# A change to a kernel

A Trainium2 kernel in raw Bass. Each change is traced through the code before it is run; then its result is given, and at the end why.

## The inputs

From the reference program:

~~~python
D_MODEL = 1024
BATCH = 1
SEQ = 512
DEPTH = 1
D_MIX = D_MODEL
D_A = D_MIX // 2
D_B = D_MIX - D_A
CHUNK = 128
H_A = 4
HD_A = D_A // H_A
H_B = 4
HD_B = D_B // H_B
CONV_W = 31
D_FF = 4 * D_MODEL
IN_COLS = 2 * D_A + 2 * D_B
EPS = 1e-6
HEAD_DIM = 64
DSA_HEADS = 8
DIFF_HEADS = 4
DIFF_DIM = 64
IDX_HEADS = 8
IDX_DIM = 64
TOPK_MAX = 256
D_FF_2 = 4 * D_MODEL
ROPE_THETA = 10000.0
Q_BLOCK = 128
NEG = -1e30
DSA_W = DSA_HEADS * HEAD_DIM
DIFF_W = DIFF_HEADS * 2 * DIFF_DIM
MIX_W = DSA_W + DIFF_W
IN_SIZES = (DSA_W, DSA_W, DSA_W,
            IDX_HEADS * IDX_DIM, IDX_DIM, IDX_HEADS,
            DIFF_W, DIFF_W, DIFF_W)
IN_COLS_2 = int(sum(IN_SIZES))
SPLIT_POINTS = tuple(int(v) for v in np.cumsum(IN_SIZES)[:-1])
f32 = jnp.float32
_drawn_inputs = setup_inputs
def setup_inputs(seed=0):
    out = dict(first_inputs(seed))
    for name, value in second_inputs(seed + 1).items():
        if name != "x":
            out[name + "_2"] = value
    return out
def setup_inputs(seed=0):
    import zlib
    import numpy as np
    out = dict(_drawn_inputs(seed))
    spreads = {}
    factors = {'sgu_ln_g': 9.54,
     'sgu_ln_b': 23.607,
     'conv_ln_b': 3.391,
     'g_post_mix_2': 3.989,
     'g_pre_mlp_2': 12.617,
     'g_post_mlp_2': 45.136,
     'g_diff_sub_2': 12.129,
     'lambda_q1_2': 43.528,
     'lambda_k1_2': 200.0,
     'lambda_q2_2': 2.781,
     'sgu_b': 3.059}
    for name, (base, spread) in spreads.items():
        noise = np.random.default_rng([zlib.crc32(name.encode()), seed]).standard_normal(out[name].shape)
        drawn = base * np.exp(spread * noise) if base else spread * noise
        out[name] = __import__('jax').numpy.asarray(drawn.astype(out[name].dtype))
    for name, factor in factors.items():
        out[name] = (out[name] * factor).astype(out[name].dtype)
    return out
~~~

## The kernel

This version passes the check below. Parts that the changes do not touch are left out, as marked.

~~~python
from contextlib import ExitStack
import math
import numpy as np
import concourse.bass as bass
from concourse import mybir
F32 = mybir.dt.float32
F32R = mybir.dt.float32r
ALU = mybir.AluOpType
ACT = mybir.ActivationFunctionType
P = 128
D = 1024
S = 512
KT = D // P
TB = S // P
# ... lines 15 to 19 left out
POOL_TAPS = 10
# ... lines 21 to 29 left out
ATT_SCALE = 64 ** -0.5
SLOTS = 4
WARM_MIDDLE, WARM_END = 4, 1
POOL_TILES = 2
# ... lines 34 to 59 left out
FILL_FROM = 21
# ... lines 61 to 65 left out
def pieces_at(n):
# ... lines 67 to 69 left out
    first = n - FILL_FROM + sum(d < n for d in doubled)
# ... lines 71 to 79 left out
for _name, _n in (("norm1", 8), ("norm2", 8), ("final", 8), ("pre_mix", 8), ("post_mix", 8),
                  ("pre_mlp", 8), ("post_mlp", 8), ("conv_b", 4), ("conv_g", 4), ("conv_lb", 4),
# ... lines 82 to 85 left out
ROW_LNG, ROW_LNB, ROW_BS, ROW_LAM = 0, S, 2 * S, 3 * S
NROWS = 3 * S + 4 * HD
def build(nc, a):
    ctx = ExitStack()
    with ctx:
# ... lines 91 to 95 left out
        def sb(name, shape, dt=F32):
            offset = place[0]
            place[0] += size(shape) + (-size(shape)) % 32
            return at(name, shape, dt, offset)
        def sem(name):
            return ctx.enter_context(nc.semaphore(name))
        x = sb("x", [P, KT, S])
        xh = sb("xh", [P, KT, S], F32R)
        xl = sb("xl", [P, KT, S], F32R)
        raw = [sb(f"raw{i}", [P, 1024]) for i in range(SLOTS)]
        wh = [sb(f"wh{i}", [P, 1024], F32R) for i in range(SLOTS)]
        wl = [sb(f"wl{i}", [P, 1024], F32R) for i in range(SLOTS)]
        uh_at = place[0]
        uh = sb("uh", [P, FH, S], F32R)
        ul_at = place[0]
        ul = sb("ul", [P, FH, S], F32R)
        ident = sb("ident", [P, P])
        ones = sb("ones", [P, P])
# ... lines 114 to 120 stand in the diff
        sq = [sb(f"sq{i}", [P, S]) for i in range(2)]
        diag = sb("diag", [P, TB, P])
        sd = sb("sd", [P, 8])
        rn = sb("rn", [P, 8])
        rn1 = sb("rn1", [P, TB])
        fgp = sb("fgp", [P, KT])
        tmp = [sb(f"tmp{i}", [P, S]) for i in range(4)]
        tmb = [sb(f"tmb{i}", [P, S]) for i in range(4)]
        ss2 = tmp[2]
        mvs = sb("mvs", [P, TB, 8])
        stats = sb("stats", [P, TB, 8])
        max8 = sb("max8", [P, 3, 8])
        wnat = sb("wnat", [P, TB, 32])
        soft = sb("soft", [P, 32])
        diff_gain = sb("diff_gain", [P, 1])
        nlam = sb("nlam", [P, 8])
# ... lines 137 to 139 left out
        vg = at("vg", [P, TB, 512], F32, uh_at + half + 8192)
# ... lines 141 to 152 left out
        va = at("va", [P, TB, 512], F32, ul_at)
        vd = at("vd", [P, TB, 512], F32, ul_at + 8192)
# ... lines 155 to 157 left out
        ym = at("ym", [P, KT, S], F32, uh_at + 8192)
        y = at("y", [P, KT, S], F32, behind)
        work = at("work", [P, TB, S], F32, behind)
# ... lines 161 to 167 left out
        relus = [sq[0], sq[1], tmb[2], tmp[3]]
        kept = [tmb[0], tmb[1], rb, ss]
        assert behind + 16384 <= nc.sbuf_usable_end, (behind + 16384, nc.sbuf_usable_end)
        bank = [ctx.enter_context(nc.psum_tensor(f"bank{i}", [P, S], F32)) for i in range(8)]
        NB = bank[7]
        xg_bank = [bank[4], bank[5]]
# ... lines 174 to 179 stand in the diff
        raw_loaded = [sem(f"raw_loaded{i}") for i in range(SLOTS)]
        high_ready, split_ready, chunk_done = sem("high_ready"), sem("split_ready"), sem("chunk_done")
        slot_open = sem("slot_open")
        half_high, half_split = sem("half_high"), sem("half_split")
        consts_ready, table_loaded, sguw_masked = sem("consts_ready"), sem("table_loaded"), sem("sguw_masked")
        sums_done, sd_ready, diag_ready, bc_done, bc_used = (
            sem("sums_done"), sem("sd_ready"), sem("diag_ready"), sem("bc_done"), sem("bc_used"))
        xh_ready, xl_ready, sq_ready, sq_added = sem("xh_ready"), sem("xl_ready"), sem("sq_ready"), sem("sq_added")
        xg_ready, x1_ready, part_done, conv_pool = sem("xg_ready"), sem("x1_ready"), sem("part_done"), sem("conv_pool")
        x1_kept, tap_ready, first_even_done = sem("x1_kept"), sem("tap_ready"), sem("first_even_done")
        evacuated, down_out = sem("evacuated"), sem("down_out")
        dve_chain = sem("dve_chain")
        sig_ready, glu_ready, conv_step = sem("sig_ready"), sem("glu_ready"), sem("conv_step")
        centered, cm_ready, head_sq, silu_ready = (
            sem("centered"), sem("cm_ready"), sem("head_sq"), sem("silu_ready"))
        u_ready, v_stats, v_std, v_factor, v_normed, v_gained, v_done = (
            sem("u_ready"), sem("v_stats"), sem("v_std"), sem("v_factor"), sem("v_normed"),
            sem("v_gained"), sem("v_done"))
        mixed, mix_used = sem("mixed"), sem("mix_used")
        mixa_high, mixa_low, mixb_high, mixb_low = (
            sem("mixa_high"), sem("mixa_low"), sem("mixb_high"), sem("mixb_low"))
        square_ready, uh_ready, ul_ready = sem("square_ready"), sem("uh_ready"), sem("ul_ready")
        natural_done, even_out_done = sem("natural_done"), sem("even_out_done")
        gain_ready, second_mean, lam_dots, x3_ready = (
            sem("gain_ready"), sem("second_mean"), sem("lam_dots"), sem("x3_ready"))
        tables_scaled, rope_step, rope_ready = sem("tables_scaled"), sem("rope_step"), sem("rope_ready")
        rope_moved = [sem("rope_moved_even"), sem("rope_moved_odd")]
        ki_ready, ki_moved, wi_transposed, wnat_ready = (
            sem("ki_ready"), sem("ki_moved"), sem("wi_transposed"), sem("wnat_ready"))
        logit_done, relu_out, score_step, top_step = (
            sem("logit_done"), sem("relu_out"), sem("score_step"), sem("top_step"))
        scores_done, shifted, exp_done, probs_ready, turned, pT_ready, pv_done, o_kept = (
# ... lines 212 to 219 stand in the diff
        @block.sync
        def _(sp):
            stream = a["wstream"]
            for k in range(KT):
                for c in {0: (0,), 2: (1,)}.get(k, ()):
                    sp.dma_start(raw[c][:], stream[c]).then_inc(raw_loaded[c], 16)
                sp.dma_start(x[:, k], a["xT"][k]).then_inc(x_loaded[k], 16)
            for c in (2, 3):
                sp.dma_start(raw[c][:], stream[c]).then_inc(raw_loaded[c], 16)
            with sp.Fori(1, CHUNKS // SLOTS) as i:
                for c in range(SLOTS):
                    sp.wait_ge(split_ready, i * SLOTS + (c - SLOTS + 1))
                    sp.dma_start(raw[c][:], stream[bass.ds(i * SLOTS + c, 1), :, :].rearrange("a p n -> (a p) n")
                                 ).then_inc(raw_loaded[c], 16)
            for n in range(CHUNKS // SLOTS * SLOTS, CHUNKS):
                sp.wait_ge(split_ready, n - SLOTS + 1)
# ... lines 236 to 242 stand in the diff
                    sp.wait_ge(pool_result, 2 * j + 2)
                    sp.dma_start(a["out"][vector_tiles + j], x[:, vector_tiles + j]).then_inc(stored, 16)
            sp.wait_ge(stored, 16 * KT)
        @block.gpsimd
        def _(pool):
            nc.gpsimd.memset(ident[:], 0.0).then_inc(consts_ready, 1)
# ... lines 249 to 251 left out
            nc.gpsimd.affine_select(out=ident[:], in_=ident[:], compare_op=ALU.not_equal, fill=1.0, base=0,
# ... lines 253 to 257 left out
            nc.gpsimd.memset(ones[:], 1.0).then_inc(consts_ready, 1)
            nc.gpsimd.memset(inv[:, 0:1], 1.0 / D).then_inc(consts_ready, 1)
            nc.gpsimd.memset(inv[:, 1:2], 1.0 / P).then_inc(consts_ready, 1)
            nc.gpsimd.memset(eps[:], EPS).then_inc(consts_ready, 1)
            nc.gpsimd.memset(gpad[:, :, 0:PAD], 0.0).then_inc(consts_ready, 1)
            def high(c):
                nc.gpsimd.tensor_scalar(wh[c][:], raw[c][:], 1.0, 1.0, ALU.mult, ALU.mult).then_inc(high_ready, 1)
# ... lines 265 to 268 left out
            for i in range(2):
                half_chunk = slice(512 * i, 512 * i + 512)
                nc.gpsimd.tensor_scalar(wh[0][:, half_chunk], raw[0][:, half_chunk], 1.0, 1.0, ALU.mult, ALU.mult
# ... lines 272 to 301 left out
            def glu(j):
                pool.wait_ge(sig_ready, j + 1)
                pool.wait_ge(glu_ready, j)
                nc.gpsimd.tensor_tensor(gpad[:, j, PAD:], gpad[:, j, PAD:], tmb[j][:], ALU.mult).then_inc(glu_ready, 1)
# ... lines 306 to 310 left out
            def conv_taps(n):
                for t in range(pool_taps[0], pool_taps[0] + n):
# ... lines 313 to 316 left out
                    elif t > 1:
                        pool.wait_ge(conv_pool, t)
                    nc.gpsimd.tensor_scalar(out[:], src, w, None, ALU.mult).then_inc(conv_pool if t == 0 else tap_ready, 1)
                    if t:
                        pool.wait_ge(tap_ready, t)
                        pool.wait_ge(conv_pool, t)
                        nc.gpsimd.tensor_tensor(conv_p[:], conv_p[:], ss[:], ALU.add).then_inc(conv_pool, 1)
                pool_taps[0] += n
            def v_shift():
                for t in range(TB):
                    pool.wait_ge(v_gained, t + 1)
                    nc.gpsimd.tensor_tensor(vg[:, t], vg[:, t], rows[:, ROW_LNB:ROW_LNB + S], ALU.add
# ... lines 329 to 341 left out
            split_rounds(C_FF1 // SLOTS, last_round)
            for n in range(last_round * SLOTS, last_round * SLOTS + SLOTS):
                split_chunk(n)
                if n == C_OUT2 + 3:
                    for h in range(DIFF_HEADS):
                        pool.wait_ge(xh_ready, 3 * KT + h + 1)
# ... lines 348 to 358 stand in the diff
            pool.wait_ge(bc_used, 15)
            for j in range(POOL_TILES):
                k = KT - POOL_TILES + j
                nc.gpsimd.tensor_tensor(y[:, k], y[:, k], rb[:], ALU.mult).then_inc(pool_result, 1)
                pool.wait_ge(pool_result, 2 * j + 1)
                nc.gpsimd.tensor_tensor(x[:, k], x[:, k], y[:, k], ALU.add).then_inc(pool_result, 1)
        @block.tensor
        def _(pe):
            mm = nc.tensor.matmul
            def three(out, wh_, wl_, mh, ml, start, stop):
                mm(out, wh_, mh, start=start, stop=False)
                mm(out, wh_, ml, start=False, stop=False)
                return mm(out, wl_, mh, start=False, stop=stop)
            def chunk_transposed(s, out, mh, ml, operand=None, tiles0=0, start=True, stop=True, hooks={}):
                for k in range(8):
                    if operand is not None:
                        pe.wait_ge(operand[0], operand[1] + k + 1)
                    ks = slice(k * P, k * P + P)
                    last = three(out, wh[s][:, ks], wl[s][:, ks], mh[:, tiles0 + k], ml[:, tiles0 + k],
# ... lines 378 to 380 left out
                last.then_inc(chunk_done, 1)
            def group_natural(n0, b0, before, between=()):
                for j in range(4):
                    s = (n0 + j) % SLOTS
                    pe.wait_ge(split_ready, n0 + j + 1)
                    for t in range(TB):
# ... lines 387 to 390 left out
                        for kk in range(2):
# ... lines 392 to 395 left out
                            last = mm(out, xl[:, k, ts], wh[s][:, ws], start=False, stop=k == 7)
                        if j == 3 and t < 3:
                            last.then_inc(natural_done, 1)
                    last.then_inc(chunk_done, 1)
                    for stage in between[j:j + 1]:
                        stage()
            def several(n0, banks, operand, between=None, evacuated_before=None, lag=0):
                for turn in range(8 + lag * (len(banks) - 1)):
                    for c, b in enumerate(banks):
# ... lines 405 to 414 left out
                        if k == 0 and evacuated_before is not None:
                            pe.wait_ge(evacuated, evacuated_before + c + 1)
                        last = three(bank[b][:], wh[s][:, ks], wl[s][:, ks], xh[:, k], xl[:, k], k == 0, k == 7)
                        if k == 7:
                            last.then_inc(chunk_done, 1)
                    if between is not None:
                        between(turn)
            def norm_sums(i, src, which, ready, count, src2=None, at=0):
                if i >= 1 and at == 0:
                    pe.wait_ge(bc_used, i)
                pe.wait_ge(ready, count)
                for t in range(TB):
                    last = mm(NB[:, at + t:at + t + 1], src[:, t * P:t * P + P], inv[:, which:which + 1],
                              start=True, stop=True)
                if src2 is not None:
                    for t in range(TB):
                        last = mm(NB[:, 4 + t:5 + t], src2[:, t * P:t * P + P], inv[:, which:which + 1],
                                  start=True, stop=True)
# ... lines 433 to 443 stand in the diff
                mm(NB[:], ones[:], diag[:].rearrange("p a b -> p (a b)"), start=True, stop=True).then_inc(bc_done, 1)
            def conv_center(h):
                if h:
                    pe.wait_ge(cm_ready, h)
                pe.wait_ge(conv_step, (h + 1) * TAPS - (POOL_TAPS if h == 3 else 0))
                mm(bank[4][:], center[:], conv_a[:, h % 2], start=True, stop=False)
                if h == 3:
                    pe.wait_ge(conv_pool, POOL_TAPS)
                    mm(bank[4][:], center[:], conv_p[:], start=False, stop=False)
                mm(bank[4][:], center[:], conv_o[:, h % 2], start=False, stop=True).then_inc(centered, 1)
            def mix_tokens(h):
                if h == 0:
                    pe.wait_ge(rows_loaded, 16)
                    pe.wait_ge(sguw_masked, 1)
                    pe.wait_ge(v_done, TB)
                pe.wait_ge(evacuated, E_U + h + 1)
                out = bank[h]
                bias = rows[:, ROW_BS + h * P:ROW_BS + h * P + P].unsqueeze(1).to_broadcast([P, TB, P])
                mm(out[:].rearrange("p (a b) -> p a b", a=TB), ident[:], bias, start=True, stop=False)
                for c in range(TB):
                    last = mm(out[:, c * P:c * P + P], vg[:, c, h * P:h * P + P], sguw[:, h],
                              start=False, stop=c == TB - 1)
                last.then_inc(mixed, 1)
            def keep_warm(turns):
                for _ in range(turns):
                    mm(bank[0][:], ones[:], mask[:], start=True, stop=True)
            pe.wait_ge(consts_ready, 11)
            several(C_GLU, (0, 1), (xl_ready, 0), lag=2)
            pe.wait_ge(split_ready, 3)
            chunk_transposed(2, bank[2][:], xh, xl, hooks={4: lambda: norm_sums(0, ss, 0, sq_added, KT)})
            pe.wait_ge(split_ready, 4)
            chunk_transposed(3, bank[3][:], xh, xl, hooks={1: lambda: norm_spread(0)})
# ... lines 476 to 493 left out
            def out1_first(o):
# ... lines 495 to 501 left out
                for k in range(4):
                    pe.wait_ge(mixa_low, k + 1)
                    ws = slice(k * 256 + o % 2 * P, k * 256 + o % 2 * P + P)
                    last = three(bank[o % 4][:], wh[n % SLOTS][:, ws], wl[n % SLOTS][:, ws], uh[:, k], ul[:, k],
                                 k == 0, k == 3)
                last.then_inc(chunk_done if o % 2 else first_even_done, 1)
            def out1_heads(o, ks):
                for k in ks:
# ... lines 510 to 516 left out
                    last = three(bank[o % 4][:], wh[n % SLOTS][:, ws], wl[n % SLOTS][:, ws],
                                 uh[:, 4 + k], ul[:, 4 + k], k == 0, k == 2)
                    if 3 * o + k in (5, 15, 23):
                        last.then_inc(chunk_done, 1)
                    elif k == 2:
                        last.then_inc(part_done, 1)
            def out1_last(o):
# ... lines 524 to 529 left out
                if o >= 4:
                    pe.wait_ge(xl_ready, KT + o - 3)
                ws = slice(o * P, o * P + P)
                last = three(bank[X1_BANKS[o % 4]][:], wh[n % SLOTS][:, ws], wl[n % SLOTS][:, ws], uh[:, 7], ul[:, 7],
                             True, True)
                last.then_inc(chunk_done if o == 7 else part_done, 1)
            for o in range(8):
# ... lines 537 to 539 left out
                if o == 6:
                    norm_sums(3, sq[0], 1, head_sq, 3)
# ... lines 542 to 548 left out
            norm_sums(4, sq[1], 1, head_sq, 4)
# ... lines 550 to 555 left out
            def feed_forward(c0, e0, down0, xl0, ul0, i, squares, together, between=None):
                for h in range(2):
                    up0 = c0 + 2 * FH * h
                    first = 0
                    if h == 0:
                        first = 1
                        several(up0, range(together), (xl_ready, xl0), between, evacuated_before=e0 - 4)
                        norms = {0: lambda: norm_sums(i, ss, 0, sq_added, squares), 5: lambda: norm_spread(i)}
                        for c in range(together, 4):
                            pe.wait_ge(split_ready, up0 + c + 1)
# ... lines 566 to 571 stand in the diff
                        for c in range(4):
                            pe.wait_ge(split_ready, r * 4 + (up0 + c + 1))
                            pe.wait_ge(evacuated, r * 4 + (e0 + h * FH + c - 3))
                            chunk_transposed((up0 + c) % SLOTS, bank[c][:], xh, xl)
                    dn0 = up0 + FH
                    for c in range(4):
# ... lines 578 to 593 left out
            def project(n, u, operand=None):
                pe.wait_ge(split_ready, n + 1)
                pe.wait_ge(evacuated, E_P2 + u - 3)
                chunk_transposed(n % SLOTS, bank[u % 4][:], xh, xl, operand=operand)
            def logits(i0):
                for i in range(i0, i0 + 4):
                    tb, h = 1 + i // HEADS, i % HEADS
                    N = (tb + 1) * P
                    if i == 0:
# ... lines 603 to 607 left out
                        pe.wait_ge(bc_used, 8)
# ... lines 609 to 618 left out
            pe.wait_ge(bc_used, 7)
# ... lines 620 to 622 left out
            for t in range(TB):
                last = nc.tensor.transpose(bank[6][:, t * 32:t * 32 + 32], tmp[3][64:96, t * P:t * P + P],
                                           ident[64:96, 64:96])
            last.then_inc(wi_transposed, 1)
# ... lines 627 to 652 left out
            def turn(n):
# ... lines 654 to 660 left out
                for j in range(tb + 1):
                    last = nc.tensor.transpose(out[:, j * P:j * P + P], probs[2 * (n % 3)][:, j * P:j * P + P], ident[:])
                last.then_inc(turned, 1)
            def values(n):
# ... lines 665 to 680 left out
                for j in range(tb + 1):
                    last = mm(out[:, tb * P:tb * P + P], v[:, j, cs], pT[n % 2][:, j * P:j * P + P],
# ... lines 683 to 688 left out
            def out2_piece(piece):
                o, k = divmod(piece, 4)
                n = C_OUT2 + o // 2
                if k == 0:
                    if o % 2 == 0:
                        pe.wait_ge(split_ready, n + 1)
                    if o == 1:
                        pe.wait_ge(bc_used, 12)
                    if o >= 2:
                        pe.wait_ge(evacuated, E_OUT2 + o - 1)
                last = out2_part(o, 4 + k, n % SLOTS, bank[(2, 7)[o % 2]])
                if k == 3:
                    last.then_inc(chunk_done if o % 2 else even_out_done, 1)
            def step(n):
# ... lines 703 to 715 left out
                if n in SPREAD_AT:
                    h = SPREAD_AT[n]
                    pe.wait_ge(bc_used, 8 + h)
# ... lines 719 to 722 left out
            for c, steps in enumerate(STEPS_AFTER):
                pe.wait_ge(split_ready, C_QA + c + 1)
                pe.wait_ge(evacuated, E_QA + max(c - 2, 0))
                chunk_transposed((C_QA + c) % SLOTS, bank[c % 3][:], xh, xl)
# ... lines 727 to 731 left out
            def out2(m, ks):
                n = C_OUT2 + 4 + m
                pe.wait_ge(split_ready, n + 1)
                if m == 0 and ks[0] == 0:
                    pe.wait_ge(xl_ready, 3 * KT + 4 + 3)
                if m == 1 and ks[0] == 0:
                    pe.wait_ge(evacuated, E_OUT2 + 8)
                for o in (2 * m, 2 * m + 1):
                    if m >= 2:
                        pe.wait_ge(evacuated, E_OUT2 + 8 + o - 3)
                    for k in ks:
                        last = out2_part(o, k, n % SLOTS, bank[OUT2_BANKS[o % 4]])
                    if ks[-1] == 3:
                        last.then_inc(chunk_done if o % 2 else even_out_done, 1)
            out2(0, range(3))
            out2(1, range(3))
            out2(0, range(3, 4))
            out2(1, range(3, 4))
            out2(2, range(4))
            out2(3, range(4))
            norm_sums_last(12, 5 * KT)
# ... lines 753 to 775 stand in the diff
                i = squares[0]
                if i >= 2:
                    act.wait_ge(sq_added, i - 1)
                A(sq[i % 2][:], src, ACT.Square, scale=scale).then_inc(sq_ready, 1)
                squares[0] += 1
            act.wait_ge(cols_loaded, 16)
            act.wait_ge(consts_ready, 11)
            for k in range(KT):
                act.wait_ge(x_loaded[k], 16)
                A(xh[:, k], x[:, k], ACT.Copy, scale=col("norm1", k)).then_inc(xh_ready, 1)
                if k >= 2:
                    act.wait_ge(xl_ready, k - 1)
                A(xg_bank[k % 2][:], x[:, k], ACT.Copy, scale=col("norm1", k)).then_inc(xg_ready, 1)
            for k in range(KT):
                if k >= 2:
                    act.wait_ge(sq_added, k - 1)
                A(sq_bank[k % 2][:], x[:, k], ACT.Square).then_inc(sq_ready, 1)
            squares[0] += KT
            act.dma_start(sguw[:], a["sguw"]).then_inc(sguw_loaded, 16)
            act.dma_start(rows[:], a["rows"].partition_broadcast(P)).then_inc(rows_loaded, 16)
            norm_sd(0)
            norm_rb(0, rb)
# ... lines 798 to 800 left out
            def head_in(h):
                act.wait_ge(centered, h + 1)
                if h >= 2:
                    act.wait_ge(bc_used, h)
                    act.wait_ge(sums_done, h)
                A(sq[h % 2][:], bank[4][:], ACT.Square).then_inc(head_sq, 1)
                A(cm[:, h % 2], bank[4][:], ACT.Copy).then_inc(cm_ready, 1)
            def head_out(h):
                act.wait_ge(bc_used, h + 2)
# ... lines 810 to 814 left out
                A(out[:], tmp[2 + h % 2][:], ACT.Silu, scale=col("conv_g", h), bias=col("conv_lb", h)
                  ).then_inc(silu_ready, 1)
                act.wait_ge(silu_ready, h + 1)
                A(uh[:, 4 + h], out[:], ACT.Copy).then_inc(mixb_high, 1)
# ... lines 819 to 821 left out
            def v_gelu(t):
# ... lines 823 to 826 left out
                A(vg[:, t], bank[t][:], ACT.Gelu, scale=rn1[:, t:t + 1]).then_inc(evacuated, 1)
            def a_high(h):
                act.wait_ge(mix_used, h + 1)
                A(uh[:, h], bank[h][:], ACT.Copy).then_inc(mixa_high, 1)
            for j in range(4):
                sigmoid(j)
            head_in(0)
            norm_sd(1)
            head_out(0)
# ... lines 836 to 842 stand in the diff
            u_gelu(0)
            u_gelu(1)
            head_in(1)
            u_gelu(2)
            norm_sd(2)
            u_gelu(3)
# ... lines 849 to 863 stand in the diff
                A(x[:, k], x1_bank[k % 4][:], ACT.Copy).then_inc(x1_kept, 1)
                act.wait_ge(x1_kept, k + 1)
                square(x[:, k])
            norm_sd(5)
            norm_rb(5, rb)
# ... lines 869 to 881 left out
            act.wait_ge(gain_ready, 1)
            for k in range(KT):
                act.wait_ge(down_out, 8 + k + 1)
                A(xh[:, k], x[:, k], ACT.Copy, scale=fgp[:, k:k + 1]).then_inc(xh_ready, 1)
                square(x[:, k])
# ... lines 887 to 893 stand in the diff
            norm_rb(7, rb2)
            def move_rope(g, dst, m):
                act.wait_ge(rope_ready, g + 1)
                for hh in range(4):
                    for part in range(2):
# ... lines 899 to 906 left out
            A(wnat[:].rearrange("p a b -> p (a b)"), bank[6][:, 0:P], ACT.Copy).then_inc(wnat_ready, 1)
            move_rope(0, qi, 0)
            move_rope(1, qi, 1)
            def relu(i0):
                for i in range(i0, i0 + 4):
# ... lines 912 to 915 left out
                    else:
                        act.wait_ge(sq_added, 4 * KT)
                    A(relus[i % 4][:, 0:N], bank[4 + i % 4][:, 0:N], ACT.Relu).then_inc(relu_out, 1)
            def natural(dst, n0, before):
                for t in range(TB):
# ... lines 921 to 924 left out
                    A(dst[:, t], bank[(1 + t) % 4][:], ACT.Copy, scale=rn1[:, t:t + 1]).then_inc(evacuated, 1)
# ... lines 926 to 937 left out
            def exp(n):
                diff, h, tb = tile_of(n)
                N = (tb + 1) * P
                for e in range(2 if diff else 1):
                    slot = 2 * (n % 3) + e
                    act.wait_ge(shifted, score_tile(n) + e + 1)
                    A(probs[slot][:, 0:N], probs[slot][:, 0:N], ACT.Exp, scale=-1.0, bias=soft[:, slot:slot + 1],
                      accum_out=soft[:, 8 + slot:9 + slot]).then_inc(exp_done, 1)
            def keep_turned(n):
# ... lines 947 to 953 left out
                A(pT[n % 2][:, 0:N], bank[3 if diff or n % 2 else 0][:, 0:N], ACT.Copy).then_inc(pT_ready, 1)
            def keep_output(h):
# ... lines 956 to 959 left out
                if h >= 2:
                    act.wait_ge(sums_done, 6 + h)
                A(kept[h][:], bank[1 if h == 3 else 6][:], ACT.Copy).then_inc(o_kept, 1)
                act.wait_ge(o_kept, h + 1)
                A(sq[h % 2][:], kept[h][:], ACT.Square).then_inc(head_sq, 1)
            def step(n):
# ... lines 966 to 969 left out
                for piece in pieces_at(n):
                    o, k = divmod(piece, 4)
                    if k == 3:
                        if o % 2:
                            act.wait_ge(chunk_done, C_OUT2 + o // 2 + 1)
                        else:
                            act.wait_ge(even_out_done, o // 2 + 1)
                        A(ym[:, o], bank[(2, 7)[o % 2]][:], ACT.Copy).then_inc(evacuated, 1)
                if n % 4 == 0 and 1 <= n // 4 <= DIFF_HEADS:
# ... lines 979 to 985 stand in the diff
                    act.wait_ge(bc_used, 9 + h)
                    A(xh[:, 4 + h], kept[h][:], ACT.Copy).then_inc(xh_ready, 1)
                if n > DIFF_TILES and n % 8 == 0:
                    pair = (n - DIFF_TILES) // 8 - 1
                    act.wait_ge(pv_done, n)
                    A(xh[:, pair], bank[(6, 1)[pair % 2]][:], ACT.Copy).then_inc(xh_ready, 1)
# ... lines 992 to 1005 left out
            for m in range(n, TILES + 1):
                step(m)
            for k in range(KT):
                act.wait_ge(evacuated, E_OUT2 + 8 + k + 1)
                if k == 0:
# ... lines 1011 to 1022 stand in the diff
            hidden(E_FF2, 2 * FH)
            for k in range(KT):
                act.wait_ge(down_out, 24 + k + 1)
# ... lines 1026 to 1034 stand in the diff
            chain = [0]
            def link(ins):
                chain[0] += 1
                ins.then_inc(dve_chain, 1)
                dve.wait_ge(dve_chain, chain[0])
            def mul(out, p, q):
                return V.tensor_tensor(out, p, q, ALU.mult)
            squares = [0]
            lows = [0]
            def add_square(acc, first):
                i = squares[0]
                dve.wait_ge(sq_ready, i + 1)
                if first:
                    V.tensor_copy(acc[:], sq[i % 2][:]).then_inc(sq_added, 1)
                else:
                    dve.wait_ge(sq_added, i)
                    V.tensor_tensor(acc[:], acc[:], sq[i % 2][:], ALU.add).then_inc(sq_added, 1)
                squares[0] += 1
            def low_part(k, src, gain):
                dve.wait_ge(xh_ready, lows[0] + 1)
                V.scalar_tensor_tensor(out=xl[:, k], in0=src, scalar=gain, in1=xh[:, k].bitcast(F32),
                                       op0=ALU.mult, op1=ALU.subtract).then_inc(xl_ready, 1)
                lows[0] += 1
            def low_of(k, src):
                dve.wait_ge(xh_ready, lows[0] + 1)
                V.tensor_tensor(xl[:, k], src, xh[:, k].bitcast(F32), ALU.subtract).then_inc(xl_ready, 1)
                lows[0] += 1
            def spread(i, r):
                if i:
                    dve.wait_ge(bc_done, i)
                V.tensor_tensor(diag[:], ident[:].unsqueeze(1).to_broadcast([P, TB, P]),
                                r.unsqueeze(2).to_broadcast([P, TB, P]), ALU.mult).then_inc(diag_ready, 1)
            def norm_diag(i, keep=None, last_squares=False):
                dve.wait_ge(sd_ready, i + 1 if i < 8 else i - 1)
# ... lines 1069 to 1076 stand in the diff
                if keep is not None:
                    link(V.tensor_copy(keep[:], rn[:, 0:TB]))
                spread(i, rn[:, 0:TB])
            dve.wait_ge(cols_loaded, 16)
            dve.wait_ge(consts_ready, 11)
            for k in range(KT):
                dve.wait_ge(xh_ready, k + 1)
                dve.wait_ge(xg_ready, k + 1)
                V.tensor_tensor(xl[:, k], xg_bank[k % 2][:], xh[:, k].bitcast(F32), ALU.subtract).then_inc(xl_ready, 1)
            lows[0] += KT
            for k in range(KT):
                dve.wait_ge(sq_ready, k + 1)
                if k == 0:
                    V.tensor_copy(ss[:], sq_bank[0][:]).then_inc(sq_added, 1)
                else:
                    dve.wait_ge(sq_added, k)
                    V.tensor_tensor(ss[:], sq_bank[k % 2][:], ss[:], ALU.add).then_inc(sq_added, 1)
            squares[0] += KT
            norm_diag(0, keep=rn1)
            dve.wait_ge(bc_used, 1)
            def value(j):
                dve.wait_ge(chunk_done, C_GLU + 2 * j + 1)
                mul(gpad[:, j, PAD:], bank[(2 * j) % 4][:], rb[:]).then_inc(evacuated, 1)
            def gate(j):
                dve.wait_ge(chunk_done, C_GLU + 2 * j + 2)
                mul(tmp[j][:], bank[(2 * j + 1) % 4][:], rb[:]).then_inc(evacuated, 1)
            def glu(j):
                dve.wait_ge(sig_ready, j + 1)
                mul(gpad[:, j, PAD:], gpad[:, j, PAD:], tmb[j][:]).then_inc(glu_ready, 1)
            steps = [0]
            DVE_TAPS = [(j, t) for j in range(4) for t in range(POOL_TAPS if j == 3 else 0, TAPS)]
            def conv(taps):
                for i in range(steps[0], steps[0] + taps):
                    j, t = DVE_TAPS[i]
                    first = t - (POOL_TAPS if j == 3 else 0)
# ... lines 1112 to 1129 left out
            def u_scale(j):
# ... lines 1131 to 1136 left out
                mul(tmp[j % 2][:], bank[j % 4][:], rb[:]).then_inc(evacuated, 1)
            def head_scale(h):
                dve.wait_ge(bc_done, h + 2)
                if h >= 2:
                    dve.wait_ge(silu_ready, h - 1)
                mul(tmp[2 + h % 2][:], cm[:, h % 2], NB[:]).then_inc(bc_used, 1)
# ... lines 1143 to 1443 left out
            def shift(n):
# ... lines 1445 to 1449 left out
                for e in range(2 if diff else 1):
# ... lines 1451 to 1453 left out
                    V.tensor_tensor_reduce(out=probs[slot][:, 0:N], in0=bank[4 + i % 2][:, 0:N], in1=m,
                                           scale=-ATT_SCALE, scalar=3e38, op0=ALU.add, op1=ALU.min,
                                           accum_out=soft[:, slot:slot + 1]).then_inc(shifted, 1)
            def normalise(n):
# ... lines 1458 to 1464 left out
                if diff:
                    dve.wait_ge(exp_done, score_tile(n) + 2)
                    link(V.reciprocal(soft[:, f:f + 2], soft[:, 8 + slot:10 + slot]))
                    mul(soft[:, f + 2:f + 3], soft[:, f + 1:f + 2], nlam[:, 5:6]).then_inc(dve_chain, 1)
                    chain[0] += 1
                    link(V.tensor_scalar(p, p, soft[:, f:f + 1], None, ALU.mult))
                    V.scalar_tensor_tensor(out=p, in0=probs[slot + 1][:, 0:N], scalar=soft[:, f + 2:f + 3],
                                           in1=p, op0=ALU.mult, op1=ALU.add).then_inc(probs_ready, 1)
                else:
                    dve.wait_ge(exp_done, score_tile(n) + 1)
                    link(V.reciprocal(soft[:, f:f + 1], soft[:, 8 + slot:9 + slot]))
                    V.tensor_scalar(p, p, soft[:, f:f + 1], None, ALU.mult).then_inc(probs_ready, 1)
            def step(n):
# ... lines 1478 to 1481 left out
                if n in (10, 18):
                    b = n // 8 - 1
                    dve.wait_ge(sd_ready, 9 + b)
                    link(V.reciprocal(rn[:, 0:8], sd[:, 0:8]))
                    spread(8 + 2 * b, rn[:, 0:4])
                if n in SPREAD_AT:
                    h = SPREAD_AT[n]
                    dve.wait_ge(bc_done, 9 + h)
                    V.scalar_tensor_tensor(out=kept[h][:], in0=kept[h][:], scalar=diff_gain[:], in1=NB[:],
                                           op0=ALU.mult, op1=ALU.mult).then_inc(bc_used, 1)
                    if h % 2 == 0:
                        spread(9 + h, rn[:, 4:8])
                if n > DIFF_TILES + 8 and n % 8 == 1:
                    pair = (n - DIFF_TILES) // 8 - 1
                    if pair == 0:
                        dve.wait_ge(xl_ready, 3 * KT + DIFF_HEADS)
# ... lines 1498 to 1502 left out
            for c, steps in enumerate(STEPS_AFTER):
# ... lines 1504 to 1516 left out
                if c == 6:
                    dve.wait_ge(top_step, marks[0])
                    for tb in range(1, TB):
                        N = (tb + 1) * P
                        V.tensor_scalar(work[:, tb, 0:N], work[:, tb, 0:N], TAKEN / 2, NEG, ALU.is_gt, ALU.mult
# ... lines 1522 to 1524 left out
                step(m)
            low_of(3, bank[1][:])
            dve.wait_ge(evacuated, E_OUT2 + 8)
            for k in range(KT):
                if k % 2:
                    dve.wait_ge(chunk_done, C_OUT2 + 4 + k // 2 + 1)
# ... lines 1531 to 1551 stand in the diff
            down_loop(C_FF2 + FH, y, False)
# ... lines 1553 to 1571 stand in the diff
    f = {k: np.asarray(v) for k, v in inputs.items()}
    f32 = np.float32
    def columns(v):
        return np.reshape(v, (-1, P)).T
    def tiles(w, n):
        k, m = w.shape
# ... lines 1578 to 1627 left out
~~~

## The check

Each version is built for the chip and then run in the instruction-level simulator with its race detector on. The run must end, and the outputs must be finite and agree with the reference within bounds. A version can fail by a data race, a semaphore race, a deadlock, NaN or inf, wrong values, a read of memory that it has not written, or a refusal by the build. The simulator fills memory that was never written with NaN and refuses most reads of bytes that still belong to an earlier tile. The race detector takes semaphore waits and drains, with what follows from them, as order. Queue order serves between TensorE's matmuls and transposes, except in the row-tile case below; on another engine it does not order a compute instruction's write after an earlier compute instruction's read, whatever the distance. It also counts as data races, when nothing orders them, two engines on one PSUM bank and 32-partition quadrant, reads included; two matmuls from different row tiles of one tiling mode into one bank and quadrant; and two Pool instructions in which different Q7 cores both read or both write the same 16 partitions, the cores being counted from each operand's start partition. A wait on an engine's compute instruction covers its earlier compute instructions. Most reads of SBUF or PSUM bytes last written under another tensor's name are refused, padding included.

## Change 1, to the kernel above

~~~diff
--- before.py
+++ after.py
@@ -114,7 +114,7 @@
         center = sb("center", [P, P])
         mask = sb("mask", [P, S])
         inv = sb("inv", [P, 2])
-        eps = sb("eps", [P, 1])
+        eps = sb("eps", [P, TB])
         cols = sb("cols", [P, NCOLS])
         rb = sb("rb", [P, S])
         ss = sb("ss", [P, S])
@@ -174,6 +174,7 @@
         sq_bank = [bank[6], bank[3]]
         conv_acc = [bank[5], bank[6]]
         x1_bank = [bank[i] for i in X1_BANKS]
+        x4_bank = [bank[4], bank[5], bank[6]]
         x_loaded = [sem(f"x_loaded{k}") for k in range(KT)]
         cols_loaded, rows_loaded, sguw_loaded, tables_loaded = (
             sem("cols_loaded"), sem("rows_loaded"), sem("sguw_loaded"), sem("tables_loaded"))
@@ -212,8 +213,10 @@
             sem("scores_done"), sem("shifted"), sem("exp_done"), sem("probs_ready"), sem("turned"),
             sem("pT_ready"), sem("pv_done"), sem("o_kept"))
         lam_exp = sem("lam_exp")
-        ym_gained, y_scaled, y_gained, x4_step = sem("ym_gained"), sem("y_scaled"), sem("y_gained"), sem("x4_step")
-        result_step, pool_result, stored = sem("result_step"), sem("pool_result"), sem("stored")
+        ym_gained, y_scaled, y_gained, x4_ready, x4_kept = (
+            sem("ym_gained"), sem("y_scaled"), sem("y_gained"), sem("x4_ready"), sem("x4_kept"))
+        scaled_result, result, pool_result, stored, last_spread = (
+            sem("scaled_result"), sem("result"), sem("pool_result"), sem("stored"), sem("last_spread"))
         def col(name, k, n=1):
             return cols[:, COLS[name] + k:COLS[name] + k + n]
         block = ctx.enter_context(nc.Block())
@@ -236,7 +239,7 @@
                 sp.dma_start(raw[n % SLOTS][:], stream[n]).then_inc(raw_loaded[n % SLOTS], 16)
             vector_tiles = KT - POOL_TILES
             for k in range(vector_tiles):
-                sp.wait_ge(result_step, 2 * (k - k % 2) + 3 + k % 2)
+                sp.wait_ge(result, k + 1)
                 sp.dma_start(a["out"][k], x[:, k]).then_inc(stored, 16)
                 if k % 3 == 2:
                     j = k // 3
@@ -348,11 +351,6 @@
                         nc.gpsimd.tensor_tensor(xl[:, 4 + h], kept[h][:], xh[:, 4 + h].bitcast(F32), ALU.subtract
                                                 ).then_inc(xl_ready, 1)
             split_rounds(last_round + 1, C_FF2 // SLOTS + 1)
-            pool.wait_ge(bc_used, 13)
-            pool.wait_ge(ym_gained, KT)
-            pool.wait_ge(y_scaled, 1)
-            for k in range(1, KT):
-                nc.gpsimd.tensor_tensor(ym[:, k], ym[:, k], rb[:], ALU.mult).then_inc(y_scaled, 1)
             split_rounds(C_FF2 // SLOTS + 1, CHUNKS // SLOTS)
             for n in range(CHUNKS // SLOTS * SLOTS, CHUNKS):
                 split_chunk(n)
@@ -433,11 +431,15 @@
                 last.then_inc(sums_done, 1)
             def norm_sums_last(i, count):
                 pe.wait_ge(bc_used, i)
-                pe.wait_ge(sq_added, count - 1)
-                pe.wait_ge(sq_ready, count)
+                mm(NB[:, 0:TB], ident[:], eps[:], start=True, stop=False)
+                pe.wait_ge(sq_added, count - 2)
                 for t in range(TB):
-                    mm(NB[:, t:t + 1], ss[:, t * P:t * P + P], inv[:, 0:1], start=True, stop=False)
-                    last = mm(NB[:, t:t + 1], sq[1][:, t * P:t * P + P], inv[:, 0:1], start=False, stop=True)
+                    mm(NB[:, t:t + 1], ss[:, t * P:t * P + P], inv[:, 0:1], start=False, stop=False)
+                for i in range(2):
+                    pe.wait_ge(sq_ready, count - 1 + i)
+                    for t in range(TB):
+                        last = mm(NB[:, t:t + 1], sq[i][:, t * P:t * P + P], inv[:, 0:1], start=False,
+                                  stop=i == 1 and t == TB - 1)
                 last.then_inc(sums_done, 1)
             def norm_spread(i):
                 pe.wait_ge(diag_ready, i + 1)
@@ -566,6 +568,8 @@
                             pe.wait_ge(evacuated, e0 + c - 3)
                             if c == 3 and i == 5:
                                 pe.wait_ge(xl_ready, xl0 + KT)
+                            elif c == 3:
+                                pe.wait_ge(sq_added, squares)
                             chunk_transposed((up0 + c) % SLOTS, bank[c][:], xh, xl,
                                              hooks=norms if c == together else {})
                     with pe.Fori(first, FH // 4) as r:
@@ -753,23 +757,24 @@
             norm_spread(12)
             keep_warm(WARM_MIDDLE)
             feed_forward(C_FF2, E_FF2, 16, 4 * KT, 2 * FH, 13, 6 * KT, 3)
-            keep_warm(WARM_END)
             norm_sums_last(14, 7 * KT)
             keep_warm(WARM_END)
             norm_spread(14)
+            mm(bank[6][:], ones[:], diag[:].rearrange("p a b -> p (a b)"), start=True, stop=True).then_inc(last_spread, 1)
         @block.scalar
         def _(act):
             A = nc.scalar.activation
             act.dma_start(cols[:], a["cols"]).then_inc(cols_loaded, 16)
             act.wait_ge(consts_ready, 11)
-            A(soft[:, 0:1], eps[:], ACT.Sqrt).then_inc(table_loaded, 1)
+            A(soft[:, 0:1], eps[:, 0:1], ACT.Sqrt).then_inc(table_loaded, 1)
             def norm_sd(i):
                 act.wait_ge(sums_done, i + 1 if i < 7 else i)
-                A(sd[:, 0:TB], NB[:, 0:TB], ACT.Sqrt, bias=eps[:]).then_inc(sd_ready, 1)
-            def norm_rb(i, out, first=None):
+                A(sd[:, 0:TB], NB[:, 0:TB], ACT.Sqrt, bias=eps[:, 0:1]).then_inc(sd_ready, 1)
+            def norm_sd_last(i):
+                act.wait_ge(sums_done, i)
+                A(sd[:, 0:TB], NB[:, 0:TB], ACT.Sqrt).then_inc(sd_ready, 1)
+            def norm_rb(i, out):
                 act.wait_ge(bc_done, i + 1)
-                if first is not None:
-                    act.wait_ge(*first)
                 A(out[:], NB[:], ACT.Copy).then_inc(bc_used, 1)
             squares = [0]
             def square(src, scale=1.0):
@@ -836,7 +841,7 @@
             for t in range(TB):
                 v_gelu(t)
             act.wait_ge(v_stats, TB)
-            A(mvs[:, :, 2:3], mvs[:, :, 1:2], ACT.Sqrt, bias=eps[:]).then_inc(v_std, 1)
+            A(mvs[:, :, 2:3], mvs[:, :, 1:2], ACT.Sqrt, bias=eps[:, 0:1]).then_inc(v_std, 1)
             act.wait_ge(v_factor, 1)
             for t in range(TB):
                 A(vg[:, t], vg[:, t], ACT.Identity, scale=mvs[:, t, 3:4], bias=mvs[:, t, 4:5]).then_inc(v_normed, 1)
@@ -849,15 +854,15 @@
             head_out(1)
             for h in range(4):
                 a_high(h)
-            A(soft[:, 0:1], eps[:], ACT.Sqrt).then_inc(table_loaded, 1)
+            A(soft[:, 0:1], eps[:, 0:1], ACT.Sqrt).then_inc(table_loaded, 1)
             head_in(2)
             norm_sd(3)
             head_out(2)
-            A(soft[:, 0:1], eps[:], ACT.Sqrt).then_inc(table_loaded, 1)
+            A(soft[:, 0:1], eps[:, 0:1], ACT.Sqrt).then_inc(table_loaded, 1)
             head_in(3)
             norm_sd(4)
             head_out(3)
-            A(soft[:, 0:1], eps[:], ACT.Sqrt).then_inc(table_loaded, 1)
+            A(soft[:, 0:1], eps[:, 0:1], ACT.Sqrt).then_inc(table_loaded, 1)
             for k in range(KT):
                 act.wait_ge(x1_ready, k + 1)
                 A(xh[:, k], x1_bank[k % 4][:], ACT.Copy, scale=col("norm2", k)).then_inc(xh_ready, 1)
@@ -887,7 +892,7 @@
                 square(x[:, k], scale=col("final", k))
             norm_sd(6)
             act.wait_ge(second_mean, 1)
-            A(sd[:, 4:8], rn[:, 4:8], ACT.Sqrt, bias=eps[:]).then_inc(sd_ready, 1)
+            A(sd[:, 4:8], rn[:, 4:8], ACT.Sqrt, bias=eps[:, 0:1]).then_inc(sd_ready, 1)
             act.wait_ge(lam_dots, 2)
             A(nlam[:, 2:4], nlam[:, 0:2], ACT.Exp).then_inc(lam_exp, 1)
             norm_rb(6, rb)
@@ -979,7 +984,7 @@
                     keep_output(n // 4 - 1)
                 if n in (9, 17):
                     act.wait_ge(sums_done, n // 8 * 2 + 7)
-                    A(sd[:, 0:8], NB[:, 0:8], ACT.Sqrt, bias=eps[:]).then_inc(sd_ready, 1)
+                    A(sd[:, 0:8], NB[:, 0:8], ACT.Sqrt, bias=eps[:, 0:1]).then_inc(sd_ready, 1)
                 if n in HIGH_AT:
                     h = HIGH_AT[n]
                     act.wait_ge(chunk_done, C_OUT2)
@@ -1011,12 +1016,13 @@
                     act.wait_ge(sums_done, 11)
                 square(ym[:, k])
                 if k == KT - 1:
-                    norm_sd(12)
+                    norm_sd_last(12)
                 A(ym[:, k], ym[:, k], ACT.Copy, scale=col("post_mix", k)).then_inc(ym_gained, 1)
-            norm_rb(12, rb, first=(y_scaled, 1))
             for k in range(KT):
-                act.wait_ge(x4_step, k + 1)
-                A(xh[:, k], x[:, k], ACT.Copy, scale=col("pre_mlp", k)).then_inc(xh_ready, 1)
+                act.wait_ge(x4_ready, k + 1)
+                A(xh[:, k], x4_bank[k % 3][:], ACT.Copy, scale=col("pre_mlp", k)).then_inc(xh_ready, 1)
+                A(x[:, k], x4_bank[k % 3][:], ACT.Copy).then_inc(x4_kept, 1)
+                act.wait_ge(x4_kept, k + 1)
                 square(x[:, k])
             norm_sd(13)
             norm_rb(13, rb)
@@ -1026,9 +1032,10 @@
                 square(y[:, k])
                 if k < KT - 1:
                     A(y[:, k], y[:, k], ACT.Copy, scale=col("post_mlp", k)).then_inc(y_gained, 1)
-            norm_sd(14)
+            norm_sd_last(14)
             A(y[:, KT - 1], y[:, KT - 1], ACT.Copy, scale=col("post_mlp", KT - 1)).then_inc(y_gained, 1)
-            norm_rb(14, rb, first=(result_step, 2))
+            act.wait_ge(last_spread, 1)
+            A(rb[:], bank[6][:], ACT.Copy).then_inc(bc_used, 1)
         @block.vector
         def _(dve):
             V = nc.vector
@@ -1069,8 +1076,8 @@
                 if i:
                     dve.wait_ge(diag_ready, i)
                 if last_squares:
-                    squares[0] += 1
-                    V.reciprocal(rn[:, 0:TB], sd[:, 0:TB]).then_inc(sq_added, 1)
+                    squares[0] += 2
+                    V.reciprocal(rn[:, 0:TB], sd[:, 0:TB]).then_inc(sq_added, 2)
                     dve.wait_ge(sq_added, squares[0])
                 else:
                     link(V.reciprocal(rn[:, 0:TB], sd[:, 0:TB]))
@@ -1531,21 +1538,47 @@
                 else:
                     dve.wait_ge(even_out_done, 4 + k // 2 + 1)
                 V.tensor_tensor(ym[:, k], bank[OUT2_BANKS[k % 4]][:], ym[:, k], ALU.add).then_inc(evacuated, 1)
-                if k:
+                if 0 < k < KT - 1:
                     add_square(ss, k == 1)
             norm_diag(12, last_squares=True)
-            dve.wait_ge(bc_done, 13)
-            dve.wait_ge(ym_gained, 1)
-            mul(ym[:, 0], ym[:, 0], NB[:]).then_inc(y_scaled, 1)
+            def x4_scale(k):
+                if k == 0:
+                    dve.wait_ge(bc_done, 13)
+                else:
+                    dve.wait_ge(xl_ready, 4 * KT + max(k - 2, 0))
+                dve.wait_ge(ym_gained, k + 1)
+                mul(x4_bank[k % 3][:], ym[:, k], NB[:]).then_inc(y_scaled if k < KT - 1 else bc_used, 1)
+            def x4_sum(k):
+                out = x4_bank[k % 3][:]
+                if k < KT - 1:
+                    dve.wait_ge(y_scaled, k + 1)
+                else:
+                    dve.wait_ge(bc_used, 13)
+                V.tensor_tensor(out, out, x[:, k], ALU.add).then_inc(x4_ready, 1)
+            def x4_low(k):
+                dve.wait_ge(x4_kept, k + 1)
+                low_part(k, x4_bank[k % 3][:], col("pre_mlp", k))
+            def x4_square(k):
+                i = squares[0]
+                dve.wait_ge(sq_ready, i + 1)
+                if k == 0:
+                    V.tensor_copy(bank[3][:], sq[i % 2][:]).then_inc(sq_added, 1)
+                else:
+                    dve.wait_ge(sq_added, i)
+                    V.tensor_tensor(bank[3][:] if k < KT - 1 else ss[:], sq[i % 2][:], bank[3][:], ALU.add
+                                    ).then_inc(sq_added, 1)
+                squares[0] += 1
+            x4_scale(0)
+            x4_scale(1)
+            x4_sum(0)
+            x4_sum(1)
             for k in range(KT):
-                dve.wait_ge(y_scaled, k + 1)
-                V.tensor_tensor(x[:, k], x[:, k], ym[:, k], ALU.add).then_inc(x4_step, 1)
-                if k:
-                    low_part(k - 1, x[:, k - 1], col("pre_mlp", k - 1))
-                    add_square(ss, k == 1)
-            dve.wait_ge(x4_step, KT)
-            low_part(KT - 1, x[:, KT - 1], col("pre_mlp", KT - 1))
-            add_square(ss, False)
+                if k < KT - 2:
+                    x4_scale(k + 2)
+                x4_low(k)
+                if k < KT - 2:
+                    x4_sum(k + 2)
+                x4_square(k)
             norm_diag(13)
             dve.wait_ge(bc_used, 14)
             hidden(0, E_FF2, 2 * FH, C_FF2)
@@ -1553,19 +1586,21 @@
             hidden(1, E_FF2, 2 * FH, C_FF2 + 2 * FH)
             for k in range(KT):
                 down_tile(k, C_FF2 + 3 * FH, y, 24)
-                if k:
+                if 0 < k < KT - 1:
                     add_square(ss, k == 1)
             norm_diag(14)
             dve.wait_ge(bc_done, 15)
             dve.wait_ge(y_gained, KT)
-            for k in range(0, KT - POOL_TILES, 2):
-                if k == 2:
-                    dve.wait_ge(bc_used, 15)
-                for j in (k, k + 1):
-                    mul(y[:, j], y[:, j], rb[:] if k else NB[:]).then_inc(result_step, 1)
-                for j in (k, k + 1):
-                    dve.wait_ge(result_step, k + j + 1)
-                    V.tensor_tensor(x[:, j], x[:, j], y[:, j], ALU.add).then_inc(result_step, 1)
+            def scale_result(k):
+                mul(bank[k][:], y[:, k], NB[:]).then_inc(scaled_result, 1)
+            def add_result(k):
+                dve.wait_ge(scaled_result, k + 1)
+                V.tensor_tensor(x[:, k], bank[k][:], x[:, k], ALU.add).then_inc(result, 1)
+            scale_result(0)
+            for k in range(KT - POOL_TILES):
+                if k + 1 < KT - POOL_TILES:
+                    scale_result(k + 1)
+                add_result(k)
 def kernel(**inputs):
     import concourse.bacc as bacc
     from concourse.bass_utils import run_bass_kernel_spmd
~~~

### Trace

1. The hunks, in order.
 - `eps` grows from [P, 1] to [P, TB].
 - `x4_bank` names banks 4, 5, 6.
 - Semaphores `x4_step`, `result_step` go; `x4_ready`, `x4_kept`, `scaled_result`, `result`, `last_spread` come.
 - Sync waits `result` k+1 per output tile.
 - Pool loses its `ym` multiply and its waits on `bc_used` 13, `ym_gained`, `y_scaled`.
 - `norm_sums_last` starts bank 7 with `ident` times `eps`, then adds `ss`, `sq[0]`, `sq[1]`.
 - `feed_forward` waits `sq_added` before bank 3.
 - The tail drops one warm-up and adds a second spread into bank 6.
 - Scalar: `eps[:, 0:1]`, `norm_sd_last`, x4 read from PSUM, `rb` taken from bank 6.
 - Vector: `last_squares` adds 2; x4 and result stages go through PSUM; two square tiles are left to TensorE.

2. Space and `eps`. `sb` pads to 32 bytes: 4 bytes and 16 bytes both take 32, so no address moves. `nc.gpsimd.memset(eps[:], EPS)` fills all four columns, and PE waits `consts_ready` 11. Closed.

3. `norm_sums_last(12, 40)` values. `ident` transposed times `eps` puts EPS in columns 0..3 with start=True; the written bits are then set there and later matmuls add. This gives EPS + sum/D, and `norm_sd_last` takes Sqrt without bias. The inner `for i in range(2)` shadows the parameter only after its use in `bc_used`. Only the final matmul has stop; the Trainium skill's PSUM page says `last_mm` has no effect on hardware, and `mix_tokens` also stops only on its last columns.

4. Square counts at 12. Squares of `ym` are numbers 32..39. Vector adds for k = 1..6, so `sq_added` goes 32 to 38. PE waits 38, then `sq_ready` 39 for number 38 in `sq[0]`, then 40 for number 39 in `sq[1]`. Scalar's number 39 needs `sq_added` 38: present. `norm_diag` adds 2, giving 40, and Scalar's number 40 needs 39, so `sq[0]` is rewritten only after the reciprocal, behind `sums_done`. At 14: 48 + 6 = 54, PE waits 54, 55, 56, with parity again 0 then 1. Nothing later needs 56 in `sq_added`.

5. Is `then_inc(sq_added, 2)` legal on Vector? The printed kernel uses 1 on compute elsewhere, and a skill line says compute semaphores go by 1. A count argument exists, and no waiter needs 39 as a distinct event. Whether the builder refuses 2 is not shown; this remains a modest risk.

6. Does the eps matmul reach bank 7 too soon? It now precedes the `sq_added` wait. Bank 7 also holds odd `out2_piece` tiles, copied by Scalar with `evacuated`. PE has passed `pe.wait_ge(evacuated, E_OUT2 + 8)` in `out2(1, ...)`, after all eight copies, so those reads are finished. `OUT2_BANKS` and the banks of the down projection stand in omitted lines; if either held 7, Vector's last reads would be unprotected. The printed lines do not show it.

7. x4 banks. `x4_scale(0)` waits `bc_done` 13, which follows Vector's own diag and so covers all its earlier PSUM reads. For k=5 the wait is `xl_ready` 32+3: `x4_low(2)` is complete, and that waited `x4_kept` 3, so both readers of bank 6 (2%3 = 5%3) are done. For k=7 it is 32+5, low of tile 4, same bank 5. The count 32 is 8+8+8 plus four heads and four pairs.

8. Same-bank pairs across engines. Scalar reads bank k%3 after `x4_ready` k+1; Vector meanwhile touches (k+2)%3, or low(k) behind `x4_kept` k+1. Bank 3 is Vector's alone; bank 0 takes warm-ups, and `several` uses 0..2. PE enters bank 3 at c == 3 only after `sq_added` 48, which the k=7 sum increments after its read. No collision.

9. Does the interleave deadlock? Vector: scale 0, 1, sum 0, 1, then trip 0: scale 2, low 0, sum 2, square 0. Scalar tile 0 needs `x4_ready` 1, gives `x4_kept` 1 and number 40. Scalar tile 2 needs sum 2 and `sq_added` 41 from square 0: both precede. Tile 7 needs sum 7 (trip 5) and `sq_added` 46 (square 5). All wants point backward.

10. `y_scaled` and `bc_used`. Scales 0..6 give `y_scaled` 1..7; scale 7 makes `bc_used` 13, awaited by sum 7 and by `norm_sums(13)`. `norm_rb(13)` makes 14, the final `rb` copy 15. PE's wait for `bc_used` 12 precedes the 13, so the increments are ordered. Bank 7 is rewritten only after the last scale.

11. `x` and `rb` ownership. `x4_sum(k)` reads `x[:, k]` before `x4_ready`; only then does Scalar overwrite it, and square waits `x4_kept`. `rb` is no longer written at 12; its next use follows `norm_rb(13)`. Pool's removed `ym` work leaves no reader: Vector reads `ym` itself after `ym_gained` k+1. `uh` later overlays `ym` behind PE work that needs `xl_ready` from lows after the last scale.

12. Operands. Each Vector instruction has at most one PSUM input: `mul(bank, y, NB)`, `bank + x`, `sq + bank[3]`, low with `xh` in SBUF. Outputs in PSUM are fp32. Pool touches no PSUM.

13. Tail. The remaining warm-up in bank 0 follows `sq_ready` 56, hence `down_tile(7)`, and precedes `bc_done` 15. Bank 6's spread follows the same chain; Scalar waits `last_spread`. Vector reads bank 7 and writes banks 0..5 while Scalar reads 6. `add_result(k)` waits `scaled_result` k+1; sync waits `result` k+1. Pool waits `bc_used` 15, behind Scalar's `y_gained` copies.

14. Weighing: no printed line gives a fault. The riskiest new access is the early eps matmul into bank 7, closed for the printed users by the `evacuated` wait in step 6 but resting on unseen bank tables for the rest; the increment by 2 comes next. The forecast is that the version passes.

Verdict before the run: it passes the check (chance of passing: 70 in 100).

### Result

The version passed the check. It also gave the right result on a Trainium2 chip.

## Why change 1 passed

A near version failed with a data race:

~~~text
RaceCondition: Single-core race (core 0)
WRITE(bank4) without proper synchronization with prior op READ(bank4) which is DVE instruction #838, but this WRITE is only synchronized with DVE instructions through #837.
[cut]
~~~

From that version to this one:

~~~diff
--- before.py
+++ after.py
@@ -1545,4 +1545,6 @@
                 if k == 0:
                     dve.wait_ge(bc_done, 13)
+                else:
+                    dve.wait_ge(xl_ready, 4 * KT + max(k - 2, 0))
                 dve.wait_ge(ym_gained, k + 1)
                 mul(x4_bank[k % 3][:], ym[:, k], NB[:]).then_inc(y_scaled if k < KT - 1 else bc_used, 1)
~~~

The riskiest place is the rotation of three PSUM banks through eight tiles. `x4_scale(3)` overwrites `x4_bank[0]`, bank 4, which `x4_low(0)` reads on the same engine shortly before. By the check's rules, queue order on Vector does not order a write after an earlier read.

In the passing version `dve.wait_ge(xl_ready, 4 * KT + max(k - 2, 0))` closes it. For k=3 it asks for 33. The earlier lows make 32, so 33 is the increment of `x4_low(0)`, and its read is over.

The near version lacks these two lines. Vector's order there is scale 2, low 0, sum 2, square 0, scale 3. The wait `y_scaled` 3 in sum 2 covers scale 2 but not the low issued after it. The message fits: the read is #838, and the write is covered only through #837. Likely #838 is low 0, #837 scale 2 and the write scale 3; the message does not name them.

Scalar's two reads of bank 4 were safe in both versions, since `x4_low(0)` waits `x4_kept` 1. The deciding rule comes from the check's text and the message.

The trace in hindsight. The forecast was right. Step 7 decided it: its counts 32+3 for k=5 and 32+5 for k=7 recount correctly, and the near version's failure shows that this wait is needed.

Step 8 is false in "Vector meanwhile touches (k+2)%3, or low(k)": while Scalar reads tile 0 in bank 4, `x4_sum(1)` may still work in bank 5, which is (k+1)%3. Its finding of no collision stands.

Step 6 rested on left-out bank tables, and step 5 left the increment by 2 as a doubt; the result settles both for this kernel.

To carry over. When tiles rotate through a few PSUM banks on Vector, check that each overwrite comes behind a wait or an explicit drain that covers the last read of that bank, even when Vector itself made that read. Count the wait value for the first reuse.
